# A change to a kernel

A Trainium2 kernel in Tile for eight cores. Each change is traced through the code before it is run; then its result is given, and at the end why.

## The inputs

From the reference program:

~~~python
D_MODEL = 1024
BATCH = 1
SEQ = 512
DEPTH = 1
HEAD_DIM = 64
N_HEADS_NSA = 8
N_KV_NSA = 2
GROUP_NSA = N_HEADS_NSA // N_KV_NSA
N_HEADS_FOX = 8
MIX_WIDTH = (N_HEADS_NSA + N_HEADS_FOX) * HEAD_DIM
NSA_Q_W = N_HEADS_NSA * HEAD_DIM
NSA_KV_W = N_KV_NSA * HEAD_DIM
FOX_W = N_HEADS_FOX * HEAD_DIM
PROJ_SIZES = (NSA_Q_W, NSA_KV_W, NSA_KV_W, NSA_KV_W, NSA_KV_W, NSA_KV_W, NSA_KV_W,
              3 * N_HEADS_NSA, FOX_W, FOX_W, FOX_W, N_HEADS_FOX)
IN_WIDTH = sum(PROJ_SIZES)
D_FF = 2816
D_PLE = 256
ROPE_THETA = 500000.0
ROT_DIM = HEAD_DIM // 4
CMP_BLOCK = 32
CMP_STRIDE = 16
CMP_HIDDEN = 256
SEL_BLOCK = 64
SEL_TOPK = 16
WINDOW = 512
NSA_Q_BLOCK = 32
FOX_Q_BLOCK = 128
FORCED_SCORE = 1e6
EPS = 1e-6
NEG = -1e30
kernel_name = 'hybrid_nsa_fox_macaron_ple'
~~~

The reference program's inputs, by name, type and shape, before any split over the cores:

~~~text
x: bfloat16 [1, 512, 1024]
p: bfloat16 [1, 1, 512, 256]
ffn1_norm: bfloat16 [1, 1024]
ffn1_wg: bfloat16 [1, 1024, 2816]
ffn1_wu: bfloat16 [1, 1024, 2816]
ffn1_wd: bfloat16 [1, 2816, 1024]
mix_norm: bfloat16 [1, 1024]
w_in: bfloat16 [1, 1024, 2848]
b_forget: bfloat16 [1, 8]
q_norm_nsa: bfloat16 [1, 64]
k_norm_cmp: bfloat16 [1, 64]
k_norm_slc: bfloat16 [1, 64]
k_norm_win: bfloat16 [1, 64]
cmp_pos_k: bfloat16 [1, 32, 64]
cmp_pos_v: bfloat16 [1, 32, 64]
cmp_k_w1: bfloat16 [1, 2048, 256]
cmp_k_w2: bfloat16 [1, 256, 64]
cmp_v_w1: bfloat16 [1, 2048, 256]
cmp_v_w2: bfloat16 [1, 256, 64]
q_norm_fox: bfloat16 [1, 64]
k_norm_fox: bfloat16 [1, 64]
out_norm_nsa: bfloat16 [1, 512]
out_norm_fox: bfloat16 [1, 512]
w_out: bfloat16 [1, 1024, 1024]
ffn2_norm: bfloat16 [1, 1024]
ffn2_wg: bfloat16 [1, 1024, 2816]
ffn2_wu: bfloat16 [1, 1024, 2816]
ffn2_wd: bfloat16 [1, 2816, 1024]
ple_gate_norm: bfloat16 [1, 1024]
ple_w_gate: bfloat16 [1, 1024, 1024]
ple_w_proj: bfloat16 [1, 256, 1024]
ple_norm: bfloat16 [1, 1024]
~~~

## The kernel

This version passes the check below. Parts that the changes do not touch are left out, as marked.

~~~python
import numpy as np
import ml_dtypes
import concourse.bass as bass
from concourse import mybir
BF = mybir.dt.bfloat16
F16 = mybir.dt.float16
F32 = mybir.dt.float32
I32 = mybir.dt.int32
AF = mybir.ActivationFunctionType
ALU = mybir.AluOpType
AX = mybir.AxisListType
GROUPS = [list(range(8))]
EPS = 1e-6
MAGIC = 1597463007.0
def input_shard_spec():
    c = ("core_a", "core_b", "hbm")
    return {
        "ffn1_wg": (None, None, c), "ffn1_wu": (None, None, c), "ffn1_wd": (None, c, None),
        "ffn2_wg": (None, None, c), "ffn2_wu": (None, None, c), "ffn2_wd": (None, c, None),
        "p": (None, None, c, None),
    }
def _consts():
    r = np.arange(128)
    eye = np.eye(128)
    causal = np.where(r[None, :] <= r[:, None], 0.0, -1e30)
    blk = ((r[:, None] // 64) == (r[None, :] // 64)).astype(np.float64)
    t = np.arange(512)
    n = np.arange(31)
    mc = np.where(16 * n[None, :] + 31 <= t[:, None], 0.0, -1e30)
    mcq = mc.reshape(4, 128, 31).transpose(1, 0, 2).reshape(128, 124)
    mct = np.zeros((128, 512))
    mct[:31] = mc.T
# ... lines 33 to 52 stand in the diff
    with tc.sbuf_pool(name="wp", bufs=1) as wp, tc.sbuf_pool(name="sp", bufs=1) as sp, \
            tc.sbuf_pool(name="tp", bufs=2) as tp, tc.psum_pool(name="ps", bufs=8) as pp:
        def psum(shape, dt=F32):
            return pp.tile(shape, dt, name="ps", tag="ps")
        def mm(o, l, r, start, stop):
            return T.matmul(o, l, r, start=start, stop=stop)
        x_sb = sp.tile([128, 4, 1024], BF, name="x_sb", tag="xsb")
        xv = ins["x"][0].rearrange("(t p) c -> p t c", p=128)
        for t in range(4):
# ... lines 62 to 69 stand in the diff
        mct = cb[0:31, 1020:1532]
        def load_ffn(nm, chunks):
            wg = wp.tile([128, 8, 352], BF, name=nm + "g")
            wu = wp.tile([128, 8, 352], BF, name=nm + "u", tag="fu")
            wd = wp.tile([128, 3, 1024], BF, name=nm + "d", tag="fd")
            gv = ins[nm + "_wg"][0].rearrange("(t p) c -> p t c", p=128)
            uv = ins[nm + "_wu"][0].rearrange("(t p) c -> p t c", p=128)
            n = 8 // chunks
            for c in range(chunks):
                S.dma_start(out=wg[:, c * n:(c + 1) * n, :], in_=gv[:, c * n:(c + 1) * n, :])
                S.dma_start(out=wu[:, c * n:(c + 1) * n, :], in_=uv[:, c * n:(c + 1) * n, :])
            dv = ins[nm + "_wd"][0]
            S.dma_start(out=wd[:, 0:2, :], in_=dv[0:256, :].rearrange("(t p) c -> p t c", p=128))
            S.dma_start(out=wd[0:96, 2, :], in_=dv[256:352, :])
            return wg, wu, wd
        f1 = load_ffn("ffn1", 4)
        S.dma_start(out=cb[:], in_=cb_d[:, :])
        x64 = wp.tile([64, 1024], BF, name="x64")
        S.dma_start(out=x64[:], in_=ins["x"][0][bass.ds(pid * 64, 64), :])
        def gain_cols(nm, parts=128):
            g = wp.tile([128, 8], BF, name="gc_" + nm)
            S.dma_start(out=g[:], in_=ins[nm][0, :].rearrange("(t p) -> p t", p=128))
# ... lines 92 to 120 stand in the diff
        S.dma_start(out=bfg[:], in_=ins["b_forget"][0, bass.ds(pid, 1)].partition_broadcast(128))
        w1, w2, pos = {}, {}, {}
        w1t = wp.tile([128, 2, 16, 256], BF, name="w1t", tag="w1")
        for si, s in enumerate(("k", "v")):
            w1[s] = w1t[:, si]
            S.dma_start(out=w1[s], in_=ins[f"cmp_{s}_w1"][0].rearrange("(j p) c -> p j c", p=128))
            w2[s] = wp.tile([128, 2, 64], BF, name="w2" + s)
# ... lines 128 to 147 stand in the diff
            i = A.preload_act_table_set(name)
            for u in tables["users"]:
                tc.add_manual_dep(i.ins, u.ins.name, NOSYNC, reason="act table order")
            tables["cur"], tables["users"] = i, []
        def act(o, i_, func, **kw):
            i = A.activation(o, i_, func, **kw)
            if tables["cur"] is not None:
                tc.add_manual_dep(i.ins, tables["cur"].ins.name, NOSYNC, reason="act table order")
            tables["users"].append(i)
            return i
        cnt = [0]
        def newton(v, shape):
            cnt[0] += 1
            tg = f"nw{shape[0]}_{shape[1]}"
            y = tp.tile(shape, F32, name="nwy", tag=tg + "y")
            a = tp.tile(shape, F32, name="nwa", tag=tg + "a")
            yi = y[:].bitcast(I32)
            V.tensor_scalar(yi, v.bitcast(I32), 1, None, op0=ALU.logical_shift_right)
            V.tensor_scalar(yi, yi, -1.0, MAGIC, op0=ALU.mult, op1=ALU.add)
            for _ in range(3):
                V.scalar_tensor_tensor(a[:], y[:], -0.5, y[:], op0=ALU.mult, op1=ALU.mult)
                V.tensor_tensor(a[:], a[:], v, op=ALU.mult)
                V.scalar_tensor_tensor(y[:], a[:], 1.5, y[:], op0=ALU.add, op1=ALU.mult)
            return y
        def bc(ap, axis, shape):
            return ap.unsqueeze(axis).broadcast_to(shape)
        def sigmoid(x, shape, nm):
            y = sp.tile(shape, F32, name=nm)
            V.tensor_scalar(y[:], x, -40.0, None, op0=ALU.max)
            act(y[:], y[:], AF.Exp, scale=-1.0)
            act(y[:], y[:], AF.Ln, bias=1.0)
            act(y[:], y[:], AF.Exp, scale=-1.0)
            return y
        eps_t = wp.tile([128, 1], F32, name="eps_t")
        P.memset(eps_t[:], EPS)
        def rsqrt(v, scale, shape):
            tg = f"rq{shape[0]}_{shape[1]}"
            y = tp.tile(shape, F32, name="rqy", tag=tg)
            act(y[:], v, AF.Ln, bias=eps_t[0:shape[0], :], scale=scale)
            act(y[:], y[:], AF.Exp, scale=-0.5)
            return y
        def scaled_and_ss(hps, gain, mat):
            n = 8 // len(hps)
            ss = psum([128, 64])
            hgs = []
            for c, h in enumerate(hps):
                sq = tp.tile([128, n * 64], BF, name="sq")
                A.activation(sq[:], h, AF.Square)
                hg = tp.tile([128, n, 64], F32, name="hg")
                V.tensor_tensor(hg[:], h.rearrange("p (d t) -> p d t", d=n), bc(gain[:, c * n:(c + 1) * n], 2, [128, n, 64]), op=ALU.mult)
                hgs.append(hg)
                for d in range(n):
                    mm(ss[:], mat, sq[:, d * 64:(d + 1) * 64], c == 0 and d == 0, c == len(hps) - 1 and d == n - 1)
            return hgs, ss
        def normed(hps, gain, odt, nm, mat=None, scale=1.0 / 1024):
            hgs, ss = scaled_and_ss(hps, gain, ones if mat is None else mat)
            R = rsqrt(ss[:], scale, [128, 64])
            res = []
            for c, hg in enumerate(hgs):
                n = hg.shape[1]
                a = sp.tile([128, n, 64], odt, name=f"{nm}_{c}")
                V.tensor_tensor(a[:], hg[:], bc(R[:], 1, [128, n, 64]), op=ALU.mult)
                res.append(a)
            return res
        def gather(a, nm):
            nch = len(a)
            n = 8 // nch
            recv = [sp.tile([128, 8, n * 64], a[0].dtype, name=f"{nm}r{c}", tag=f"ag{c}") for c in range(nch)]
            with tc.collective(replica_groups=GROUPS, shared_outs=[r[:] for r in recv], sems=nch) as cc:
                incs = [cc.remote_dma_broadcast_einops(recv[c][:], a[c][:].rearrange("p d t -> p (d t)"),
                                                       remote_sem=cc.sems[c], repeat="R p f -> S p R f") for c in range(nch)]
                for c in range(nch):
                    cc.wait_inc(cc.sems[c], incs[c], acquire=[recv[c][:]])
            return [recv[d // n][:, :, (d % n) * 64:(d % n + 1) * 64] for d in range(8)]
        FT = [128, 128, 96]
        def ffn(rhs, wts, resid, nm, nch=2):
# ... lines 224 to 237 stand in the diff
                m = FT[ft]
                g, u = gu[ft, 0][0:m, :], gu[ft, 1][0:m, :]
                th = tp.tile([128, 512], F32, name="th")
                act(th[0:m, :], g, AF.Tanh, scale=0.5)
                s = tp.tile([128, 512], F32, name="sl")
# ... lines 243 to 251 stand in the diff
                up(2, d)
            glu(2)
            if nm == "f1":
                preload("natural_log_exp_and_others")
            n = 8 // nch
# ... lines 257 to 273 stand in the diff
                for c in range(nch):
                    cc.wait_inc(cc.sems[c], incs[c], acquire=[recv[c][:]])
            hs = []
            for c in range(nch):
                h = psum([128, n * 64])
                for i, rt in enumerate(resid[c]):
                    mm(h[:], ident, rt, i == 0, False)
                for s in range(8):
                    mm(h[:], qident, recv[c][:, s, :], False, s == 7)
                hs.append(h[:])
            return hs
        def hilo(hs, nm):
            res = []
            for c, h in enumerate(hs):
                w_ = 512 // len(hs)
                hi = sp.tile([128, w_], BF, name=f"{nm}hi{c}")
                lo = sp.tile([128, w_], BF, name=f"{nm}lo{c}")
                A.copy(hi[:], h)
                V.tensor_tensor(lo[:], h, hi[:], op=ALU.subtract)
# ... lines 293 to 310 stand in the diff
            T.transpose(pt[:, d, :], x64[:, d * 128:(d + 1) * 128], ident[0:64, 0:64])
        V.tensor_copy(xo[:], pt[:].rearrange("p d t -> p (d t)"))
        h1 = ffn([xT[:, d, :] for d in range(8)], f1, [[xo[:, 0:256]], [xo[:, 256:512]]], "f1")
# ... lines 314 to 361 stand in the diff
        V.scalar_tensor_tensor(ab[:], xf[:], -1.0, xf[:], op0=ALU.mult, op1=ALU.max)
        ex = sp.tile([128, 4], F32, name="ex")
        act(ex[:], ab[:], AF.Exp, scale=-1.0)
        ln = sp.tile([128, 4], F32, name="ln")
        act(ln[:], ex[:], AF.Ln, bias=1.0)
# ... lines 367 to 416 stand in the diff
        kr = rsqrt(ks[0:31, :], 1.0 / 64, [31, 1])
        kcn = sp.tile([32, 64], F16, name="kcn")
        V.scalar_tensor_tensor(kcn[0:31, :], cvp[0:31, 0, :], kr[:], gkc[0:31, :], op0=ALU.mult, op1=ALU.mult)
# ... lines 420 to 462 stand in the diff
            mm(sc[:, i, :], qkT[0:64, 0, i * 128:(i + 1) * 128], kcmT[:], False, i == 3)
# ... lines 464 to 532 stand in the diff
        oT = sp.tile([128, 8, 64], BF, name="oT")
        A.copy(oT[:].rearrange("p a b -> p (a b)"), pt[:])
        om = sp.tile([128, 8, 64], BF, name="om")
        with tc.collective(replica_groups=GROUPS, shared_outs=[om[:]], sems=1) as cc:
            inc = cc.remote_dma_broadcast_einops(om[:], oT[:], remote_sem=cc.sems[0], rearrange="R p S f -> S p R f")
            cc.wait_inc(cc.sems[0], inc, acquire=[om[:]])
        (mx,) = normed([om[:].rearrange("p a b -> p (a b)")], gout, F16, "mx", mat=blk, scale=1.0 / 512)
        h2 = []
        for c in range(2):
            hp = psum([128, 256])
            mm(hp[:], ident, h1hl[c][0], True, False)
            mm(hp[:], ident, h1hl[c][1], False, False)
            for d in range(4):
                for r in range(8):
                    mm(hp[:, d * 64:(d + 1) * 64], wo[:, r, (c * 4 + d) * 128:(c * 4 + d + 1) * 128], mx[:, r, :], False, d == 3 and r == 7)
            h2.append(hp[:])
        h2hl = hilo(h2, "h2")
        a2 = normed(h2, gf2, F16, "a2")
        a2T = gather(a2, "a2")
        ptp = psum([128, 2, 64], BF)
        for i in range(2):
            T.transpose(ptp[:, i, :], p64[:, i * 128:(i + 1) * 128], ident[0:64, 0:64])
        pTt = sp.tile([128, 2, 64], BF, name="pTt")
        V.tensor_copy(pTt[:], ptp[:])
        ep = psum([128, 512])
        for d in range(8):
            for i in range(2):
                mm(ep[:, d * 64:(d + 1) * 64], wpp[:, i, d * 128:(d + 1) * 128], pTt[:, i, :], i == 0, i == 1)
        gpnh = sp.tile([128, 8], F32, name="gpnh")
        V.tensor_scalar(gpnh[:], gpn[:], 0.5, None, op0=ALU.mult)
        (e,) = normed([ep[:]], gpnh, F32, "e")
        h3 = ffn(a2T, f2, h2hl, "f2")
        hgs, ss = scaled_and_ss(h3, gpl, ones)
        v3 = tp.tile([128, 64], F32, name="v3")
        V.tensor_scalar(v3[:], ss[:], 1.0 / 1024, EPS, op0=ALU.mult, op1=ALU.add)
        R3 = newton(v3[:], [128, 64])
        a3 = []
        for c in range(2):
            a = sp.tile([128, 4, 64], F16, name=f"a3_{c}")
            V.tensor_tensor(a[:], hgs[c][:], bc(R3[:], 1, [128, 4, 64]), op=ALU.mult)
            a3.append(a)
        for c in range(2):
            zg = psum([128, 256])
            for d in range(4):
                for k in range(8):
                    mm(zg[:, d * 64:(d + 1) * 64], wpg[:, k, (c * 4 + d) * 128:(c * 4 + d + 1) * 128], a3[k // 4][:, k % 4, :], k == 0, k == 7)
            tz = tp.tile([128, 256], F32, name="tz")
            act(tz[:], zg[:], AF.Tanh, scale=0.5)
            ge = tp.tile([128, 256], F32, name="ge")
# ... lines 582 to 584 left out
            pt = psum([64, 4, 128], BF)
            for d in range(4):
                T.transpose(pt[:, d, :], of[:, d * 64:(d + 1) * 64], ident)
            os_ = sp.tile([64, 512], BF, name=f"os{c}")
            A.copy(os_[:], pt[:].rearrange("p a b -> p (a b)"))
            og = (wp if c == 0 else sp).tile([64, 8, 512], BF, name=f"og{c}", tag="wo" if c == 0 else "xsb")
            with tc.collective(replica_groups=GROUPS, shared_outs=[og[:]], sems=1) as cc:
                inc = cc.remote_dma_broadcast_einops(og[:], os_[:], remote_sem=cc.sems[0], repeat="R p f -> S p R f")
                cc.wait_inc(cc.sems[0], inc, acquire=[og[:]])
            S.dma_start(out=out.rearrange("(r p) f -> p r f", p=64)[:, :, c * 512:(c + 1) * 512], in_=og[:])
~~~

## The check

Each version is built for the chip and then run in the instruction-level simulator with its race detector on. The run must end, and the outputs must be finite and agree with the reference within bounds. A version can fail by a data race, a semaphore race, a deadlock, NaN or inf, wrong values, a read of memory that it has not written, or a refusal by the build. The simulator fills memory that was never written with NaN and refuses most reads of bytes that still belong to an earlier tile. Tile gives a tile its slot at its first write; tiles of one tag take their slots in the order in which the code first writes them, while other ready work may be reordered; a deadlock over slots is found when the kernel is built.

## Change 1, to the kernel above

~~~diff
--- before.py
+++ after.py
@@ -33,20 +33,28 @@
     cb = np.concatenate([eye, -eye, np.ones((128, 128)), causal, causal.T, blk, 0.25 * eye, mcq, mct], 1)
     cb = cb.astype(ml_dtypes.bfloat16)
     inv = 500000.0 ** (-np.arange(0, 16, 2) / 16.0)
-    ang = t[:, None].astype(np.float32) * inv[None, :].astype(np.float32)
-    cosx = np.ones((512, 64), np.float32)
-    cosx[:, 0:8] = np.cos(ang)
-    cosx[:, 8:16] = np.cos(ang)
-    sins = np.concatenate([-np.sin(ang), np.sin(ang)], 1)
-    pm = lambda a: a.reshape(4, 128, -1).transpose(1, 0, 2).reshape(128, -1)
-    cf = np.concatenate([np.triu(np.ones((128, 128))), np.ones((128, 128)), pm(cosx), pm(sins)], 1).astype(np.float32)
-    return cb, cf
+    ang = (t[:, None].astype(np.float32) * inv[None, :].astype(np.float32)).T
+    perm = np.zeros((128, 128))
+    cos = np.ones((128, 512))
+    sin = np.zeros((128, 512))
+    for o in (0, 64):
+        for i in range(8):
+            perm[o + 8 + i, o + i] = 1.0
+            perm[o + i, o + 8 + i] = 1.0
+        cos[o:o + 8] = np.cos(ang)
+        cos[o + 8:o + 16] = np.cos(ang)
+        sin[o:o + 8] = np.sin(ang)
+        sin[o + 8:o + 16] = -np.sin(ang)
+    c16 = np.concatenate([perm, eye[:, 64:128], perm[:, 64:128], cos, sin], 1).astype(np.float16)
+    cf = np.concatenate([np.triu(np.ones((128, 128))), np.ones((128, 128))], 1).astype(np.float32)
+    return cb, cf, c16
 def kernel(tc, ins, outs):
     nc = tc.nc
     V, A, P, T, S = nc.vector, nc.scalar, nc.gpsimd, nc.tensor, nc.sync
-    cb_np, cf_np = _consts()
+    cb_np, cf_np, c16_np = _consts()
     cb_d = nc.inline_tensor(cb_np, name="cbf")
     cf_d = nc.inline_tensor(cf_np, name="cff")
+    c16_d = nc.inline_tensor(c16_np, name="c16d")
     id16_d = nc.inline_tensor(np.eye(128).astype(np.float16), name="id16")
     pid = S.partition_id()
     out = outs[0][0]
@@ -62,8 +70,8 @@
             S.dma_start(out=x_sb[:, t, :], in_=xv[:, t, :])
         id16 = wp.tile([128, 128], F16, name="id16s")
         S.dma_start(out=id16[:], in_=id16_d[:, :])
-        g1row = wp.tile([128, 1024], BF, name="g1row")
-        S.dma_start(out=g1row[:], in_=ins["ffn1_norm"][0, :].partition_broadcast(128))
+        gf1 = wp.tile([128, 8], BF, name="gc_f1")
+        S.dma_start(out=gf1[:], in_=ins["ffn1_norm"][0, :].rearrange("(t p) -> p t", p=128))
         cb = wp.tile([128, cb_np.shape[1]], BF, name="cb")
         ident, negid, ones, cmask, cmaskT, blk, qident = [cb[:, i * 128:(i + 1) * 128] for i in range(7)]
         mcq = cb[:, 896:1020]
@@ -92,29 +100,36 @@
             return g
         gmix = gain_cols("mix_norm")
         w = ins["w_in"][0]
-        win = wp.tile([128, 8, 644], BF, name="win")
+        win = wp.tile([128, 8, 708], BF, name="win")
         def wpiece(col, src, n):
             S.dma_start(out=win[:, :, col:col + n], in_=src.rearrange("(t p) c -> p t c", p=128))
         def kvsrc(i):
             return w[:, 512 + i * 128:512 + (i + 1) * 128][:, bass.ds((pid // 4) * 64, 64)]
-        wpiece(320, w[:, bass.ds(1280 + pid * 3, 3)], 3)
-        wpiece(323, w[:, bass.ds(2840 + pid, 1)], 1)
-        for col, i in ((0, 0), (64, 1), (128, 3), (192, 5)):
-            wpiece(col, kvsrc(i), 64)
-        wpiece(256, w[:, bass.ds(2328 + pid * 64, 64)], 64)
-        wpiece(324, w[:, bass.ds(pid * 64, 64)], 64)
-        wpiece(388, w[:, bass.ds(1304 + pid * 64, 64)], 64)
-        wpiece(452, kvsrc(2), 64)
-        wpiece(516, w[:, bass.ds(1816 + pid * 64, 64)], 64)
-        wpiece(580, kvsrc(4), 64)
+        wpiece(0, w[:, bass.ds(pid * 64, 64)], 64)
+        wpiece(64, w[:, bass.ds(1304 + pid * 64, 64)], 64)
+        wpiece(128, kvsrc(2), 64)
+        wpiece(192, w[:, bass.ds(1816 + pid * 64, 64)], 64)
+        wpiece(256, kvsrc(4), 64)
+        wpiece(320, kvsrc(0), 64)
+        wpiece(384, kvsrc(1), 64)
+        wpiece(512, kvsrc(3), 64)
+        wpiece(576, kvsrc(5), 64)
+        wpiece(640, w[:, bass.ds(2328 + pid * 64, 64)], 64)
+        wpiece(704, w[:, bass.ds(1280 + pid * 3, 3)], 3)
+        wpiece(707, w[:, bass.ds(2840 + pid, 1)], 1)
+        P.tensor_copy(win[:, :, 448:512], win[:, :, 384:448])
         cf = wp.tile([128, cf_np.shape[1]], F32, name="cf")
         S.dma_start(out=cf[:], in_=cf_d[:, :])
         triu, onesf = cf[:, 0:128], cf[:, 128:256]
-        cosx = cf[:, 256:512].rearrange("p (t d) -> p t d", t=4)
-        sins = cf[:, 512:576].rearrange("p (t d) -> p t d", t=4)
-        gh = wp.tile([128, 5, 64], BF, name="gh")
-        for i, nm in enumerate(("q_norm_nsa", "q_norm_fox", "k_norm_slc", "k_norm_fox", "k_norm_win")):
-            S.dma_start(out=gh[:, i, :], in_=ins[nm][0, :].partition_broadcast(128))
+        c16 = wp.tile([128, c16_np.shape[1]], F16, name="c16")
+        S.dma_start(out=c16[:], in_=c16_d[:, :])
+        perm, shift, shiftp = c16[:, 0:128], c16[:, 128:192], c16[:, 192:256]
+        cos2, sin2 = c16[:, 256:768], c16[:, 768:1280]
+        gh = wp.tile([128, 3], BF, name="gh")
+        for i, (a, b) in enumerate((("q_norm_nsa", "q_norm_fox"), ("k_norm_slc", "k_norm_fox"), ("k_norm_win", None))):
+            for o, nm in ((0, a), (64, b)):
+                if nm:
+                    S.dma_start(out=gh[o:o + 64, i:i + 1], in_=ins[nm][0, :].rearrange("(p o) -> p o", o=1))
         gkc = wp.tile([32, 64], BF, name="gkc")
         S.dma_start(out=gkc[0:31, :], in_=ins["k_norm_cmp"][0, :].partition_broadcast(31))
         bfg = wp.tile([128, 1], BF, name="bfg")
@@ -128,20 +143,6 @@
             S.dma_start(out=w2[s][:], in_=ins[f"cmp_{s}_w2"][0].rearrange("(j p) c -> p j c", p=128))
             pos[s] = wp.tile([128, 16], BF, name="pos" + s)
             S.dma_start(out=pos[s][:], in_=ins[f"cmp_pos_{s}"][0].rearrange("(j a) d -> (a d) j", a=2))
-        gout = wp.tile([128, 8], BF, name="gout")
-        S.dma_start(out=gout[0:64, :], in_=ins["out_norm_nsa"][0, :].rearrange("(r p) -> p r", p=64))
-        S.dma_start(out=gout[64:128, :], in_=ins["out_norm_fox"][0, :].rearrange("(r p) -> p r", p=64))
-        wo = wp.tile([128, 8, 1024], BF, name="wo", tag="wo")
-        S.dma_start(out=wo[0:64], in_=ins["w_out"][0][0:512, :].rearrange("(r p) c -> p r c", p=64))
-        S.dma_start(out=wo[64:128], in_=ins["w_out"][0][512:1024, :].rearrange("(r p) c -> p r c", p=64))
-        gf2 = gain_cols("ffn2_norm")
-        f2 = load_ffn("ffn2", 1)
-        gpl = gain_cols("ple_gate_norm")
-        gpn = gain_cols("ple_norm")
-        wpp = wp.tile([128, 2, 1024], BF, name="wpp")
-        S.dma_start(out=wpp[:], in_=ins["ple_w_proj"][0].rearrange("(t p) c -> p t c", p=128))
-        p64 = wp.tile([64, 256], BF, name="p64")
-        S.dma_start(out=p64[:], in_=ins["p"][0, 0])
         NOSYNC = mybir.DependencyInfo(mybir.DependencyClass.NoSync, mybir.DependencyReason.DATA)
         tables = {"cur": None, "users": []}
         def preload(name):
@@ -224,14 +225,16 @@
             wg, wu, wd = wts
             hid = sp.tile([128, 3, 512], BF, name=nm + "hid", tag="hid")
             gu = {}
-            def up(ft, d):
+            def up(ft, d, h=None):
                 m = FT[ft]
                 for k, wt in ((0, wg), (1, wu)):
-                    if d == 0:
+                    if (ft, k) not in gu:
                         gu[ft, k] = psum([128, 512])
                     r = rhs[d]
                     o = gu[ft, k][0:m, :]
-                    if len(r.shape) == 3:
+                    if h is not None:
+                        o, r = o[:, h * 256:(h + 1) * 256], r[:, h * 256:(h + 1) * 256]
+                    elif len(r.shape) == 3:
                         o = o.rearrange("p (a b) -> p a b", a=8)
                     mm(o, wt[:, d, ft * 128:ft * 128 + m], r, d == 0, d == 7)
             def glu(ft):
@@ -243,9 +246,10 @@
                 V.scalar_tensor_tensor(s[0:m, :], th[0:m, :], 1.0, g, op0=ALU.add, op1=ALU.mult)
                 V.tensor_tensor(hid[0:m, ft, :], s[0:m, :], u, op=ALU.mult)
             preload("exp_and_others")
-            for d in range(8):
-                up(0, d)
-                up(1, d)
+            for h in ((0, 1) if nm == "f1" else (None,)):
+                for d in range(8):
+                    up(0, d, h)
+                    up(1, d, h)
             glu(0)
             glu(1)
             for d in range(8):
@@ -257,17 +261,19 @@
             send = [sp.tile([128, 8, n, 64], BF, name=f"{nm}s{c}", tag=f"snd{c}") for c in range(nch)]
             recv = [sp.tile([128, 8, n * 64], BF, name=f"{nm}v{c}", tag=f"rcv{c}") for c in range(nch)]
             for c in range(nch):
-                for i in range(n):
-                    d = c * n + i
-                    o = psum([128, 512])
-                    for ft in range(3):
-                        m = FT[ft]
-                        mm(o[:], wd[0:m, ft, d * 128:(d + 1) * 128], hid[0:m, ft, :], ft == 0, ft == 2)
-                    ov = o[:].rearrange("p (r t) -> p r t", r=8)
-                    if d % 2 == 0:
-                        A.copy(send[c][:, :, i, :], ov)
-                    else:
-                        V.tensor_copy(send[c][:, :, i, :], ov)
+                os_ = [psum([128, 512]) for _ in range(n)]
+                for fts in ((0, 1), (2,)):
+                    for i in range(n):
+                        d = c * n + i
+                        for ft in fts:
+                            m = FT[ft]
+                            mm(os_[i][:], wd[0:m, ft, d * 128:(d + 1) * 128], hid[0:m, ft, :], ft == 0, ft == 2)
+                        if ft == 2:
+                            ov = os_[i][:].rearrange("p (r t) -> p r t", r=8)
+                            if d % 2 == 0:
+                                A.copy(send[c][:, :, i, :], ov)
+                            else:
+                                V.tensor_copy(send[c][:, :, i, :], ov)
             with tc.collective(replica_groups=GROUPS, shared_outs=[r[:] for r in recv], sems=nch) as cc:
                 incs = [cc.remote_dma_broadcast_einops(recv[c][:], send[c][:].rearrange("p r n t -> p r (n t)"),
                                                        remote_sem=cc.sems[c], rearrange="R p S f -> S p R f") for c in range(nch)]
@@ -293,18 +299,25 @@
                 res.append([hi[:], lo[:]])
             return res
         preload("natural_log_exp_and_others")
+        warm = wp.tile([128, 512], BF, name="warm")
+        P.memset(warm[:], 0.0)
+        def heat(n):
+            o = psum([128, 512])
+            for _ in range(n):
+                mm(o[:], warm[:, 0:128], warm[:], True, True)
+        heat(20)
         xT = sp.tile([128, 8, 512], F16, name="xT", tag="xT")
         for t in range(4):
-            junk = tp.tile([128, 1024], BF, name="junk")
+            junk = tp.tile([128, 1024], BF, name="junk", tag="sl")
             ssx = tp.tile([128, 1], F32, name="ssx")
             A.activation(junk[:], x_sb[:, t, :], AF.Square, accum_out=ssx[:])
             rx = rsqrt(ssx[:], 1.0 / 1024, [128, 1])
-            xn = tp.tile([128, 1024], F16, name="xn")
-            V.scalar_tensor_tensor(xn[:], x_sb[:, t, :], rx[:], g1row[:], op0=ALU.mult, op1=ALU.mult)
+            xn = tp.tile([128, 1024], F16, name="xn", tag="th")
+            V.tensor_scalar(xn[:], x_sb[:, t, :], rx[:], None, op0=ALU.mult)
             pt = psum([128, 8, 128], F16)
             for d in range(8):
                 T.transpose(pt[:, d, :], xn[:, d * 128:(d + 1) * 128], id16[:])
-            A.copy(xT[:, :, t * 128:(t + 1) * 128], pt[:])
+            V.tensor_tensor(xT[:, :, t * 128:(t + 1) * 128], pt[:], bc(gf1[:], 2, [128, 8, 128]), op=ALU.mult)
         xo = sp.tile([128, 512], BF, name="xo")
         pt = psum([128, 8, 64], BF)
         for d in range(8):
@@ -314,48 +327,181 @@
         h1hl = hilo(h1, "h1")
         a1 = normed(h1, gmix, F16, "a1")
         aT = gather(a1, "a1")
-        ghf = sp.tile([128, 5, 64], F32, name="ghf")
-        P.tensor_scalar(ghf[:, 0:2, :], gh[:, 0:2, :], 0.125, None, op0=ALU.mult)
-        P.tensor_copy(ghf[:, 2:5, :], gh[:, 2:5, :])
-        tabA = sp.tile([128, 4, 5, 64], F32, name="tabA")
-        tabB = sp.tile([128, 4, 3, 16], F32, name="tabB")
-        for t in range(4):
-            P.tensor_copy(tabA[:, t, :, :], ghf[:])
-            P.tensor_tensor(tabA[:, t, 0::2, 0:16], ghf[:, 0::2, 0:16], bc(cosx[:, t, 0:16], 1, [128, 3, 16]), op=ALU.mult)
-            P.tensor_tensor(tabB[:, t, :, 0:8], ghf[:, 0::2, 8:16], bc(sins[:, t, 0:8], 1, [128, 3, 8]), op=ALU.mult)
-            P.tensor_tensor(tabB[:, t, :, 8:16], ghf[:, 0::2, 0:8], bc(sins[:, t, 8:16], 1, [128, 3, 8]), op=ALU.mult)
+        cosA = wp.tile([128, 512], F16, name="cosA")
+        sinA = wp.tile([128, 512], F16, name="sinA")
+        P.tensor_copy(cosA[0:64, :], cos2[0:64, :])
+        P.memset(cosA[64:128, :], 1.0)
+        P.tensor_copy(sinA[0:64, :], sin2[0:64, :])
+        P.memset(sinA[64:128, :], 0.0)
+        ghf = sp.tile([128, 3], F32, name="ghf")
+        P.tensor_scalar(ghf[:, 0:1], gh[:, 0:1], 0.125, None, op0=ALU.mult)
+        P.tensor_copy(ghf[:, 1:2], gh[:, 1:2])
+        P.memset(ghf[64:128, 2:3], 1.0)
+        P.tensor_copy(ghf[0:64, 2:3], gh[0:64, 2:3])
+        ctab = wp.tile([128, 3, 512], F16, name="ctab")
+        stab = wp.tile([128, 3, 512], F16, name="stab")
+        for g in range(3):
+            P.tensor_scalar(ctab[:, g, :], (cosA[:] if g < 2 else cos2), ghf[:, g:g + 1], None, op0=ALU.mult)
+            P.tensor_scalar(stab[:, g, :], (sinA[:] if g < 2 else sin2), ghf[:, g:g + 1], None, op0=ALU.mult)
         bfc = sp.tile([128, 1], F32, name="bfc")
         P.tensor_copy(bfc[:], bfg[:])
+        vv = sp.tile([128, 4, 3, 65], BF, name="vv")
+        P.memset(vv[:, :, :, 64:65], 1.0)
+        vcm = sp.tile([32, 65], BF, name="vcm")
+        P.memset(vcm[:], 1.0)
+        aF = sp.tile([128, 8, 512], F16, name="aF", tag="xT")
+        cps_ = []
+        for d in range(8):
+            cps_.append(V.tensor_copy(aF[:, d, :].rearrange("p (r t) -> p r t", r=8), aT[d]))
+        SYNC = mybir.DependencyInfo(mybir.DependencyClass.Sync, mybir.DependencyReason.DATA)
+        def gated(**kw):
+            i = S.dma_start(**kw)
+            tc.add_manual_dep(i.ins, cps_[7].ins.name, SYNC, reason="load behind the exchange")
+            return i
+        gout = wp.tile([128, 8], BF, name="gout")
+        gated(out=gout[0:64, :], in_=ins["out_norm_nsa"][0, :].rearrange("(r p) -> p r", p=64))
+        gated(out=gout[64:128, :], in_=ins["out_norm_fox"][0, :].rearrange("(r p) -> p r", p=64))
+        wo = wp.tile([128, 8, 1024], BF, name="wo", tag="wo")
+        gated(out=wo[0:64], in_=ins["w_out"][0][0:512, :].rearrange("(r p) c -> p r c", p=64))
+        gated(out=wo[64:128], in_=ins["w_out"][0][512:1024, :].rearrange("(r p) c -> p r c", p=64))
+        gf2 = gain_cols("ffn2_norm")
+        f2 = load_ffn("ffn2", 1)
+        gpl = gain_cols("ple_gate_norm")
+        gpn = gain_cols("ple_norm")
+        wpp = wp.tile([128, 2, 1024], BF, name="wpp")
+        gated(out=wpp[:], in_=ins["ple_w_proj"][0].rearrange("(t p) c -> p t c", p=128))
+        p64 = wp.tile([64, 256], BF, name="p64")
+        gated(out=p64[:], in_=ins["p"][0, 0])
+        G = [psum([128, 512]) for _ in range(4)]
+        def proj(g, d):
+            mm(G[g][:].rearrange("p (a b) -> p a b", a=8), win[:, d, g * 128:(g + 1) * 128], aT[d], d == 0, d == 7)
+        for d in range(4):
+            for g in range(4):
+                proj(g, d)
+        qkT = sp.tile([128, 3, 512], F16, name="qkT")
+        kcT = {k: sp.tile([128, 512], BF, name="kcT" + k) for k in ("k", "v")}
+        pre = {}
+        def post1(g):
+            zs = tp.tile([128, 512], F16, name="zs")
+            A.copy(zs[:], G[g][:])
+            t1 = sp.tile([128, 512], F16, name=f"t1{g}")
+            t2 = sp.tile([128, 512], F16, name=f"t2{g}")
+            sq = sp.tile([128, 512], BF, name=f"sqz{g}")
+            V.tensor_tensor(sq[:], zs[:], zs[:], op=ALU.mult)
+            V.tensor_tensor(t1[:], zs[:], ctab[:, g, :], op=ALU.mult)
+            V.tensor_tensor(t2[:], zs[:], stab[:, g, :], op=ALU.mult)
+            pre[g] = (sq, t1, t2)
+        def post2(g):
+            sq, t1, t2 = pre[g]
+            ss = psum([128, 512])
+            mm(ss[:], blk, sq[:], True, True)
+            ro = psum([128, 512])
+            mm(ro[:], id16[:], t1[:], True, False)
+            mm(ro[:], perm, t2[:], False, True)
+            m = 128 if g < 2 else 64
+            R = rsqrt(ss[:], 1.0 / 64, [128, 512])
+            V.tensor_tensor(qkT[0:m, g, :], ro[0:m, :], R[0:m, :], op=ALU.mult)
+            if g == 2:
+                lo = psum([64, 512])
+                mm(lo[:], shift, t1[:], True, False)
+                mm(lo[:], shiftp, t2[:], False, True)
+                V.tensor_copy(kcT["k"][64:128, 0:511], ro[64:128, 1:512])
+                A.copy(kcT["k"][0:64, :], lo[:])
+        for g in range(4):
+            for d in range(4, 8):
+                proj(g, d)
+            if g < 3:
+                post1(g)
+            if g == 2:
+                post2(0)
+        V.tensor_copy(kcT["v"][0:64, :], G[3][0:64, :])
+        A.copy(kcT["v"][64:128, 0:511], G[3][64:128, 1:512])
+        post2(1)
+        gafl = sp.tile([128, 4, 4], F32, name="gafl")
+        def vproj(c):
+            z = psum([128, 2, 196])
+            for i in range(2):
+                t = 2 * c + i
+                for d in range(8):
+                    mm(z[:, i, :], aF[:, d, t * 128:(t + 1) * 128], win[:, d, 512:708], d == 0, d == 7)
+            V.tensor_copy(gafl[:, 2 * c:2 * c + 2, :], z[:, :, 192:196])
+            A.copy(vv[:, 2 * c:2 * c + 2, :, 0:64], z[:, :, 0:192].rearrange("p t (a b) -> p t a b", a=3))
+        vproj(0)
+        post2(2)
+        vproj(1)
+        mall = sp.tile([128, 4, 4], F32, name="mall")
+        dg = sp.tile([128, 4, 4, 128], BF, name="dg")
+        units = {
+            "s": (qkT[0:64, 0, :], qkT[0:64, 1, :], 0),
+            "w": (qkT[0:64, 0, :], qkT[0:64, 2, :], 1),
+            "f": (qkT[64:128, 0, :], qkT[64:128, 1, :], 2),
+        }
+        pTall = sp.tile([128, 3, 4, 512], BF, name="pTall", tag="xsb")
+        oab = sp.tile([128, 4, 2, 64], BF, name="oab")
+        acc = sp.tile([128, 4, 64], F32, name="oacc")
+        crow = sp.tile([3, 512], BF, name="crow")
+        ncol = sp.tile([128, 4], F32, name="ncol")
+        def diag(u):
+            V.tensor_tensor(dg[:, u], bc(negid, 1, [128, 4, 128]), bc(mall[:, u, :], 2, [128, 4, 128]), op=ALU.mult)
+        def scores(u):
+            qT, kT, ui = units[u]
+            for i in range(4):
+                sp_ = psum([128, 512])
+                n = 128 * (i + 1)
+                mm(sp_[:, 0:n], qT[:, i * 128:(i + 1) * 128], kT[:, 0:n], True, False)
+                if u == "f":
+                    mm(sp_[:, 0:n], ones[0:3, :], crow[:, 0:n], False, False)
+                mm(sp_[:, n - 128:n], ident, cmask, False, True)
+                V.tensor_reduce(mall[:, ui, i:i + 1], sp_[:, 0:n], axis=AX.X, op=ALU.max)
+            diag(ui)
+        def probs(u):
+            qT, kT, ui = units[u]
+            for j in range(4):
+                st = psum([128, 512])
+                n = 512 - 128 * j
+                mm(st[:, 0:n], kT[:, j * 128:(j + 1) * 128], qT[:, j * 128:512], True, False)
+                mm(st[:, 0:n], ones, dg[:, ui, j:4, :].rearrange("p a b -> p (a b)"), False, False)
+                mm(st[:, 0:128], ident, cmaskT, False, True)
+                bias = ncol[:, j:j + 1] if u == "f" else 0.0
+                act(pTall[:, ui, j, j * 128:512], st[:, 0:n], AF.Exp, bias=bias)
+        def merge(u, O):
+            rc = tp.tile([128, 4], F32, name="rc")
+            if u == "f":
+                V.reciprocal(rc[:], O[:, :, 64])
+                V.tensor_tensor(oab[:, :, 1, :], O[:, :, 0:64], bc(rc[:], 2, [128, 4, 64]), op=ALU.mult)
+                return
+            k = "csw".index(u)
+            V.tensor_scalar(rc[:], O[:, :, 64], 1e-30, None, op0=ALU.max)
+            V.reciprocal(rc[:], rc[:])
+            V.tensor_tensor(rc[:], sg[:, :, k], rc[:], op=ALU.mult)
+            if u == "c":
+                V.tensor_tensor(acc[:], O[:, :, 0:64], bc(rc[:], 2, [128, 4, 64]), op=ALU.mult)
+            else:
+                t2 = tp.tile([128, 4, 64], F32, name="t2m")
+                V.tensor_tensor(t2[:], O[:, :, 0:64], bc(rc[:], 2, [128, 4, 64]), op=ALU.mult)
+                P.tensor_tensor(acc[:] if u == "s" else oab[:, :, 0, :], acc[:], t2[:], op=ALU.add)
+        def values(u):
+            qT, kT, ui = units[u]
+            O = psum([128, 4, 65])
+            for i in range(4):
+                for j in range(i + 1):
+                    mm(O[:, i, :], pTall[:, ui, j, i * 128:(i + 1) * 128], vv[:, j, ui, :], j == 0, j == i)
+            merge(u, O[:])
+        scores("s")
         posb = sp.tile([128, 4, 1], F32, name="posb")
-        pb = psum([128, 4])
+        pb = psum([128, 4, 32])
         for si, s in enumerate(("k", "v")):
             for m in range(2):
                 for j in range(16):
-                    mm(pb[:, si * 2 + m:si * 2 + m + 1], w1[s][:, j, m * 128:(m + 1) * 128], pos[s][:, j:j + 1], j == 0, j == 15)
-        V.tensor_copy(posb[:].rearrange("p a b -> p (a b)"), pb[:])
-        vv = sp.tile([128, 4, 3, 65], BF, name="vv")
-        P.memset(vv[:, :, :, 64:65], 1.0)
-        kvc = sp.tile([128, 4, 4, 64], BF, name="kvc")
-        gafl = sp.tile([128, 4, 4], F32, name="gafl")
-        aF = sp.tile([128, 8, 512], F16, name="aF", tag="xT")
-        for d in range(8):
-            V.tensor_copy(aF[:, d, :].rearrange("p (r t) -> p r t", r=8), aT[d])
-        def lhs(d, t):
-            return aF[:, d, t * 128:(t + 1) * 128]
-        for t in range(4):
-            z = psum([128, 324])
-            for d in range(8):
-                mm(z[:], lhs(d, t), win[:, d, 0:324], d == 0, d == 7)
-            V.tensor_copy(gafl[:, t, :], z[:, 320:324])
-            A.copy(vv[:, t, :, 0:64], z[:, 128:320].rearrange("p (a b) -> p a b", a=3))
-            A.copy(kvc[:, t, :, :].rearrange("p (a b) c -> p a b c", a=2),
-                   bc(z[:, 0:128].rearrange("p (a b) -> p a b", a=2), 2, [128, 2, 2, 64]))
-            ra = tp.tile([128, 16], F32, name="ra")
-            rb = tp.tile([128, 16], F32, name="rb")
-            V.tensor_tensor(ra[:], z[:, 0:16], cosx[:, t, 0:16], op=ALU.mult)
-            V.tensor_tensor(rb[:, 0:8], z[:, 8:16], sins[:, t, 0:8], op=ALU.mult)
-            V.tensor_tensor(rb[:, 8:16], z[:, 0:8], sins[:, t, 8:16], op=ALU.mult)
-            V.tensor_tensor(kvc[:, t, 0:2, 0:16], bc(ra[:], 1, [128, 2, 16]), bc(rb[:], 1, [128, 2, 16]), op=ALU.add)
+                    mm(pb[:, si * 2 + m, 0:31], w1[s][:, j, m * 128:(m + 1) * 128], kcT[s][:, 2 * j:2 * j + 481:16], j == 0, j == 15)
+                for j in range(16):
+                    mm(pb[:, si * 2 + m, 31:32], w1[s][:, j, m * 128:(m + 1) * 128], pos[s][:, j:j + 1], j == 0, j == 15)
+        V.tensor_copy(posb[:], pb[:, :, 31:32])
+        hb = sp.tile([128, 4, 31], F32, name="hb")
+        V.tensor_tensor(hb[:], pb[:, :, 0:31], posb[:].broadcast_to([128, 4, 31]), op=ALU.add)
+        wpg = wp.tile([128, 8, 1024], BF, name="wpg", tag="w1")
+        gated(out=wpg[:], in_=ins["ple_w_gate"][0].rearrange("(t p) c -> p t c", p=128))
+        scores("w")
         xf = sp.tile([128, 4], F32, name="xf")
         V.tensor_scalar(xf[:], gafl[:, :, 3], bfc[:], None, op0=ALU.add)
         ab = sp.tile([128, 4], F32, name="ab")
@@ -367,50 +513,34 @@
         mn = sp.tile([128, 4], F32, name="mn")
         V.tensor_scalar(mn[:], xf[:], 0.0, -1.0, op0=ALU.min, op1=ALU.mult)
         nlf = sp.tile([128, 4], F32, name="nlf")
-        V.tensor_tensor(nlf[:], ln[:], mn[:], op=ALU.add)
+        P.tensor_tensor(nlf[:], ln[:], mn[:], op=ALU.add)
         sg = sigmoid(gafl[:, :, 0:3], [128, 4, 3], "sg")
         cps = psum([128, 4])
         mm(cps[:], triu, nlf[:], True, False)
         for t in range(3):
             mm(cps[:, t + 1:4], onesf, nlf[:, t:t + 1].broadcast_to([128, 3 - t]), False, t == 2)
-        ncol = sp.tile([128, 4], F32, name="ncol")
-        V.tensor_copy(ncol[:], cps[:])
+        A.copy(ncol[:], cps[:])
         c3 = sp.tile([128, 4, 3], BF, name="c3")
         res = sp.tile([128, 4], F32, name="cres")
-        V.tensor_copy(c3[:, :, 0], ncol[:])
-        V.tensor_tensor(res[:], ncol[:], c3[:, :, 0], op=ALU.subtract)
-        V.tensor_copy(c3[:, :, 1], res[:])
-        V.tensor_tensor(c3[:, :, 2], res[:], c3[:, :, 1], op=ALU.subtract)
+        P.tensor_copy(c3[:, :, 0], ncol[:])
+        P.tensor_tensor(res[:], ncol[:], c3[:, :, 0], op=ALU.subtract)
+        P.tensor_copy(c3[:, :, 1], res[:])
+        P.tensor_tensor(c3[:, :, 2], res[:], c3[:, :, 1], op=ALU.subtract)
+        probs("s")
         crp = psum([128, 4, 128], BF)
         for t in range(4):
             T.transpose(crp[0:3, t, :], c3[:, t, :], ident)
-        crow = sp.tile([3, 512], BF, name="crow")
-        V.tensor_copy(crow[:], crp[0:3].rearrange("p a b -> p (a b)"))
-        kcT = {}
-        for si, s in enumerate(("k", "v")):
-            pt = psum([128, 512], BF)
-            for t in range(4):
-                T.transpose(pt[:, t * 128:(t + 1) * 128], kvc[:, t, 2 * si:2 * si + 2, :].rearrange("p a b -> p (a b)"), ident)
-            kcT[s] = sp.tile([128, 512], BF, name="kcT" + s)
-            V.tensor_copy(kcT[s][0:64, :], pt[0:64, :])
-            A.copy(kcT[s][64:128, 0:511], pt[64:128, 1:512])
-        hidp = psum([128, 4, 31])
-        for si, s in enumerate(("k", "v")):
-            for m in range(2):
-                for j in range(16):
-                    mm(hidp[:, si * 2 + m, :], w1[s][:, j, m * 128:(m + 1) * 128], kcT[s][:, 2 * j:2 * j + 481:16], j == 0, j == 15)
-        hb = sp.tile([128, 4, 31], F32, name="hb")
-        V.tensor_tensor(hb[:], hidp[:], posb[:].broadcast_to([128, 4, 31]), op=ALU.add)
+        A.copy(crow[:], crp[0:3].rearrange("p a b -> p (a b)"))
         ht = sigmoid(hb[:], [128, 4, 31], "ht")
         hs = sp.tile([128, 4, 31], BF, name="hs")
-        V.tensor_tensor(hs[:], ht[:], hb[:], op=ALU.mult)
+        P.tensor_tensor(hs[:], ht[:], hb[:], op=ALU.mult)
+        scores("f")
+        probs("w")
         cvp = psum([32, 2, 64])
         for si, s in enumerate(("k", "v")):
             for m in range(2):
                 mm(cvp[0:31, si, :], hs[:, si * 2 + m, :], w2[s][:, m, :], m == 0, m == 1)
-        vcm = sp.tile([32, 65], BF, name="vcm")
-        P.memset(vcm[:], 1.0)
-        V.tensor_copy(vcm[0:31, 0:64], cvp[0:31, 1, :])
+        A.copy(vcm[0:31, 0:64], cvp[0:31, 1, :])
         kj = sp.tile([32, 64], F32, name="kj")
         ks = sp.tile([32, 1], F32, name="ks")
         A.activation(kj[0:31, :], cvp[0:31, 0, :], AF.Square, accum_out=ks[0:31, :])
@@ -420,43 +550,7 @@
         pt = psum([64, 32], F16)
         T.transpose(pt[:, 0:31], kcn[0:31, :], id16[0:31, 0:31])
         kcmT = sp.tile([64, 31], F16, name="kcmT")
-        V.tensor_copy(kcmT[:], pt[:, 0:31])
-        wpg = wp.tile([128, 8, 1024], BF, name="wpg", tag="w1")
-        S.dma_start(out=wpg[:], in_=ins["ple_w_gate"][0].rearrange("(t p) c -> p t c", p=128))
-        qk = sp.tile([128, 4, 6, 64], F16, name="qk")
-        P.memset(qk[:, :, 5, :], 0.0)
-        ss5 = sp.tile([128, 4, 5], F32, name="ss5")
-        qkT = sp.tile([128, 3, 512], F16, name="qkT")
-        for t in range(4):
-            z = psum([128, 5, 64])
-            for d in range(8):
-                mm(z[:].rearrange("p a b -> p (a b)"), lhs(d, t), win[:, d, 324:644], d == 0, d == 7)
-            sq5 = tp.tile([128, 5, 64], F32, name="sq5", tag="junk")
-            A.activation(sq5[:], z[:], AF.Square)
-            V.tensor_reduce(ss5[:, t, :], sq5[:], axis=AX.X, op=ALU.add)
-            zA = tp.tile([128, 5, 64], F32, name="zA")
-            V.tensor_tensor(zA[:], z[:], tabA[:, t], op=ALU.mult)
-            zb = tp.tile([128, 3, 16], F32, name="zb")
-            V.tensor_tensor(zb[:, :, 0:8], z[:, 0::2, 8:16], tabB[:, t, :, 0:8], op=ALU.mult)
-            V.tensor_tensor(zb[:, :, 8:16], z[:, 0::2, 0:8], tabB[:, t, :, 8:16], op=ALU.mult)
-            V.tensor_tensor(zA[:, 0::2, 0:16], zA[:, 0::2, 0:16], zb[:], op=ALU.add)
-            r5 = rsqrt(ss5[:, t, :], 1.0 / 64, [128, 5])
-            V.tensor_tensor(qk[:, t, 0:5, :], zA[:], bc(r5[:], 2, [128, 5, 64]), op=ALU.mult)
-            pt = psum([128, 3, 128], F16)
-            for i in range(3):
-                T.transpose(pt[:, i, :], qk[:, t, 2 * i:2 * i + 2, :].rearrange("p a b -> p (a b)"), id16[:])
-            A.copy(qkT[:, :, t * 128:(t + 1) * 128], pt[:])
-        mall = sp.tile([128, 4, 4], F32, name="mall")
-        dg = sp.tile([128, 4, 4, 128], BF, name="dg")
-        units = {
-            "s": (qkT[0:64, 0, :], qkT[0:64, 1, :], 0, 0),
-            "w": (qkT[0:64, 0, :], qkT[0:64, 2, :], 1, 1),
-            "f": (qkT[64:128, 0, :], qkT[64:128, 1, :], 2, 2),
-        }
-        def diag(u):
-            V.tensor_tensor(dg[:, u], bc(negid, 1, [128, 4, 128]), bc(mall[:, u, :], 2, [128, 4, 128]), op=ALU.mult)
-        pTall = sp.tile([128, 3, 4, 512], BF, name="pTall", tag="xsb")
-        O = {}
+        A.copy(kcmT[:], pt[:, 0:31])
         sc = psum([128, 4, 31])
         mm(sc[:].rearrange("p a b -> p (a b)"), ident, mcq, True, False)
         for i in range(4):
@@ -464,69 +558,20 @@
         V.tensor_reduce(mall[:, 3, :], sc[:], axis=AX.X, op=ALU.max)
         V.tensor_scalar(mall[:, 3, :], mall[:, 3, :], -1e29, None, op0=ALU.max)
         diag(3)
+        probs("f")
         sct = psum([32, 512])
         mm(sct[0:31, :], kcmT[:], qkT[0:64, 0, :], True, False)
         mm(sct[0:31, :], ident[0:31, 0:31], mct, False, False)
         mm(sct[0:31, :], ones[:, 0:31], dg[:, 3].rearrange("p a b -> p (a b)"), False, True)
         pc = sp.tile([32, 512], BF, name="pc")
         act(pc[0:31, :], sct[0:31, :], AF.Exp)
-        O["c"] = psum([128, 4, 65])
+        Oc = psum([128, 4, 65])
         for i in range(4):
-            mm(O["c"][:, i, :], pc[0:31, i * 128:(i + 1) * 128], vcm[0:31, :], True, True)
-        def scores(u):
-            qT, kT, vi, ui = units[u]
-            for i in range(4):
-                sp_ = psum([128, 512])
-                n = 128 * (i + 1)
-                mm(sp_[:, 0:n], qT[:, i * 128:(i + 1) * 128], kT[:, 0:n], True, False)
-                if u == "f":
-                    mm(sp_[:, 0:n], ones[0:3, :], crow[:, 0:n], False, False)
-                mm(sp_[:, n - 128:n], ident, cmask, False, True)
-                V.tensor_reduce(mall[:, ui, i:i + 1], sp_[:, 0:n], axis=AX.X, op=ALU.max)
-            diag(ui)
-        def probs(u):
-            qT, kT, vi, ui = units[u]
-            for j in range(4):
-                st = psum([128, 512])
-                n = 512 - 128 * j
-                mm(st[:, 0:n], kT[:, j * 128:(j + 1) * 128], qT[:, j * 128:512], True, False)
-                mm(st[:, 0:n], ones, dg[:, ui, j:4, :].rearrange("p a b -> p (a b)"), False, False)
-                mm(st[:, 0:128], ident, cmaskT, False, True)
-                bias = ncol[:, j:j + 1] if u == "f" else 0.0
-                act(pTall[:, ui, j, j * 128:512], st[:, 0:n], AF.Exp, bias=bias)
-        def values(u):
-            qT, kT, vi, ui = units[u]
-            O[u] = psum([128, 4, 65])
-            for i in range(4):
-                for j in range(i + 1):
-                    mm(O[u][:, i, :], pTall[:, ui, j, i * 128:(i + 1) * 128], vv[:, j, vi, :], j == 0, j == i)
-        scores("s")
-        scores("w")
-        probs("s")
-        scores("f")
+            mm(Oc[:, i, :], pc[0:31, i * 128:(i + 1) * 128], vcm[0:31, :], True, True)
+        merge("c", Oc[:])
         values("s")
-        probs("w")
         values("w")
-        probs("f")
         values("f")
-        oab = sp.tile([128, 4, 2, 64], BF, name="oab")
-        acc = sp.tile([128, 4, 64], F32, name="oacc")
-        for k, u in enumerate(("c", "s", "w")):
-            sm = tp.tile([128, 4], F32, name="sm")
-            V.tensor_scalar(sm[:], O[u][:, :, 64], 1e-30, None, op0=ALU.max)
-            rc = tp.tile([128, 4], F32, name="rc")
-            V.reciprocal(rc[:], sm[:])
-            V.tensor_tensor(rc[:], sg[:, :, k], rc[:], op=ALU.mult)
-            if k == 0:
-                V.tensor_tensor(acc[:], O[u][:, :, 0:64], bc(rc[:], 2, [128, 4, 64]), op=ALU.mult)
-            else:
-                t2 = tp.tile([128, 4, 64], F32, name="t2")
-                V.tensor_tensor(t2[:], O[u][:, :, 0:64], bc(rc[:], 2, [128, 4, 64]), op=ALU.mult)
-                dst = acc[:] if k == 1 else oab[:, :, 0, :]
-                V.tensor_tensor(dst, acc[:], t2[:], op=ALU.add)
-        rcf = tp.tile([128, 4], F32, name="rcf")
-        V.reciprocal(rcf[:], O["f"][:, :, 64])
-        V.tensor_tensor(oab[:, :, 1, :], O["f"][:, :, 0:64], bc(rcf[:], 2, [128, 4, 64]), op=ALU.mult)
         pt = psum([128, 512], BF)
         for t in range(4):
             T.transpose(pt[:, t * 128:(t + 1) * 128], oab[:, t].rearrange("p a b -> p (a b)"), ident)
~~~

### Trace

1. The diff, in order.
- `_consts`: cos/sin become [128,512] feature-major; new `perm`, `c16` (F16); `cf` shrinks to 256 columns.
- `gf1` [128,8] replaces `g1row`.
- `win` goes from 644 to 708 columns, reordered, with a Pool copy 384:448 -> 448:512; new tiles `c16`, `gh` [128,3].
- Loads of `gout`, `wo`, ffn2, `wpp`, `p64` move later, several `gated`.
- `up` takes halves `h`; `os_` holds four PSUM tiles per chunk.
- `heat`; `junk`/`xn` take tags `sl`/`th`; the gain moves into the `xT` write.
- The projection becomes `G[0..3]`, `post1`, `post2`, `vproj`; `pb` gains hidden columns; `merge` replaces the closing loop; some small operations move to ACT or Pool.

2. Constants. `c16` has 128+64+64+512+512 = 1280 columns, and the slices 0:128, 128:192, 192:256, 256:768, 768:1280 agree. Is the rotation sign kept? `perm[o+8+i, o+i]` makes output i take t2 at 8+i, whose table is -sin times that source's gain. Output 8+i takes t2 at i with +sin. The removed code gave z_i·cos - z_{8+i}·sin and z_{8+i}·cos + z_i·sin, with the source's gain on the cross term. These match.

3. `win`. Pieces: 0 q_nsa, 64 q_fox, 128 kvsrc(2), 192 k_fox, 256 kvsrc(4), 320 kvsrc(0), 384 kvsrc(1), its copy at 448, 512 kvsrc(3), 576 kvsrc(5), 640 fox v, 704:707 gates, 707 forget. All 708 columns are written before use. G0 is (q_nsa, q_fox), G1 (k_slc, k_fox), G2 (k_win, k_cmp), G3 (v_cmp, v_cmp). `z[:, :, 192:196]` is columns 704:708 and `vv` order s, w, f is kept.

4. Gains. `gh[64:128, 2]` is never loaded; does anything read it? `P.tensor_scalar(ghf[:, 0:1]...)` and the column 1 copy read filled columns, `P.memset(ghf[64:128, 2:3], 1.0)` fills the rest, and the last copy reads `gh[0:64, 2:3]` only. k_cmp therefore gets gain 1 and rotation, as the removed `ra`/`rb` code gave. `cosA`/`sinA` rows 64:128 are 1 and 0, so fox q and k are unrotated. No unwritten byte is read.

5. Halved `up`. Does the start of h=1 damage h=0? By the PSUM page of the Trainium skill, a first matmul clears bits of the whole bank on its quadrants, but not data. For h=0 the trips d=0..7 end on columns 0:256 before h=1, d=0 starts columns 256:512 in that bank. Columns 0:256 receive no more additions, so the sums stand. For f2, `h` is None and the 3-D view is used as before. `(ft,k) not in gu` creates each tile once.

6. `xT` write. pt is F16 in PSUM and gf1 is SBUF: one PSUM input on VectorE. `gf1[p,t]` is norm[t·128+p], and xT[p,d,·] is feature d·128+p, so the gain lands on the right feature. xn is 1024·2 = 2048 B, th 512·4 = 2048 B; junk and s are also 2048 B.

7. PSUM slots, eight for tag `ps`. f1: four gu tiles, consumed by glu(0) and glu(1), then two, consumed by glu(2), then four `os_`. In the down loop the last `ft` of (0,1) is 1, so no copy; in (2,) it is 2 and each bank is copied out. Chunk 1 takes four more, and every one is read within its own chunk.
   Projection: G holds four; post2(0) adds ss and ro, which makes six at most. Its t1 and R come from ACT and DVE work on G0 written earlier. G3 is read before post2(1). post2(2) uses ss, ro, lo; `vproj` one; `scores` and `probs` one per trip. Each O is merged before the next. No tile needs a slot whose last reader comes later in the code.

8. `heat`: `warm` is set by Pool first, 20 matmuls write one bank, and nothing reads it. Its release follows the matmuls.

9. `post2` shapes. `mm(lo[:], shift, t1)` yields t1 rows 64..127 on 0..63; `shiftp` adds the rotated rows, so lo equals ro[64:128]. kcT["k"][64:128] takes columns 1:512 into 0:511. Is column 511 of the upper half read? The slice `2*j:2*j+481:16` at j=0 touches 0..480, at j=7 14..494, at j=15 30..510. Never 511. kcT["v"] has the same shape from G3. `qkT[0:m, g, :]` leaves rows 64:128 of g=2 unset; units read only 0:64 of it.
   The product has ro in PSUM and R in SBUF, which VectorE allows.

10. `pb` [128,4,32] is 512 B in one bank. For each (si,m), 31 columns finish with j=15, then column 31 starts its own group; the clear touches bits only. `posb` reads column 31 and `hb` adds it to 0:31, the former hidden plus position. `vproj`: 2·196·4 = 1568 B, i=0 closed before i=1.

11. `gated`: the dependency points at `cps_[7]`, with argument order matching the passing `add_manual_dep(i.ins, u.ins.name, ...)`. Could the SP queue wait for ever? `cps_[7]` needs aT from the exchange traced earlier and the freed xT slot, neither needing these loads. `wpg` shares tag `w1` and is emitted after the `pb` matmuls, the last readers of w1t. Its wait ends before the next exchange is needed.

12. Late readers. `crow` is copied by ACT before `scores("f")`. `ncol` is written from cps before `probs("f")`. `sg` precedes `merge("c")`, which sets acc; `merge("s")` adds into it and `merge("w")` writes oab[:, :, 0]. `merge("f")` writes oab[:, :, 1]. Pool operands (c3, res, nlf, hs, acc, t2m) are all SBUF, and PSUM copies sit on ACT or DVE. Pool chains such as c3 to res stay on the same partitions, hence the same Q7 core. Ln and Exp both run under `natural_log_exp_and_others` until the second ffn's preload.

13. Space, as a difference in bytes. wp: -2048+1024-1280-634+16+2560+1024+2048+6144 = +8854. sp: about -12356+9216 = -3140. tp, two buffers: about 2·(-6772+4096) = -5352. Net about +360 B, small growth over a building version.

14. Precision. zs, t1 and t2 are F16 and the squares BF16, summed in fp32; rounding of the squares averages over 64 terms. The cross-rotation uses F16 matmuls with 0/1 weights, which add nothing beyond the input rounding.

15. Nothing traced fails. The riskiest access is the read of kcT at upper-half columns up to 510, closed by the writes `[64:128, 0:511]`; next is the gated SP queue, closed by `cps_[7]` depending only on earlier work. The forecast is that the version passes, with residual risk in space padding and the manual dependency.

Verdict before the run: it passes the check (chance of passing: 82 in 100).

### Result

The version passed the check.

## Why change 1 passed

A near version read memory that it had not written, or went out of bounds:

~~~text
concourse.bass_interp.WorkerFailure: Worker process crashed during simulation: 1 (exit code 1), 2 (exit code 1), 3 (exit code 1), 4 (exit code 1), 5 (exit code 1), 6 (exit code 1), 7 (exit code 1), 8 (exit code 1)
Worker 1 raised RuntimeError: Attempt to read data for sbuf tensor qkT_568 (id: 87) accessed memory that's partially uninitialized
(The other workers' errors are in this exception's `raised`, and on stderr.)
~~~

From that version to this one:

~~~diff
--- before.py
+++ after.py
@@ -337,5 +337,11 @@
         P.tensor_scalar(ghf[:, 0:1], gh[:, 0:1], 0.125, None, op0=ALU.mult)
         P.tensor_copy(ghf[:, 1:2], gh[:, 1:2])
+        P.memset(ghf[64:128, 2:3], 1.0)
         P.tensor_copy(ghf[0:64, 2:3], gh[0:64, 2:3])
+        ctab = wp.tile([128, 3, 512], F16, name="ctab")
+        stab = wp.tile([128, 3, 512], F16, name="stab")
+        for g in range(3):
+            P.tensor_scalar(ctab[:, g, :], (cosA[:] if g < 2 else cos2), ghf[:, g:g + 1], None, op0=ALU.mult)
+            P.tensor_scalar(stab[:, g, :], (sinA[:] if g < 2 else sin2), ghf[:, g:g + 1], None, op0=ALU.mult)
         bfc = sp.tile([128, 1], F32, name="bfc")
         P.tensor_copy(bfc[:], bfg[:])
@@ -383,6 +389,6 @@
             sq = sp.tile([128, 512], BF, name=f"sqz{g}")
             V.tensor_tensor(sq[:], zs[:], zs[:], op=ALU.mult)
-            V.tensor_tensor(t1[:], zs[:], (cosA if g < 2 else cos2)[:], op=ALU.mult)
-            V.tensor_tensor(t2[:], zs[:], (sinA if g < 2 else sin2)[:], op=ALU.mult)
+            V.tensor_tensor(t1[:], zs[:], ctab[:, g, :], op=ALU.mult)
+            V.tensor_tensor(t2[:], zs[:], stab[:, g, :], op=ALU.mult)
             pre[g] = (sq, t1, t2)
         def post2(g):
@@ -395,5 +401,5 @@
             m = 128 if g < 2 else 64
             R = rsqrt(ss[:], 1.0 / 64, [128, 512])
-            V.scalar_tensor_tensor(qkT[0:m, g, :], ro[0:m, :], ghf[0:m, g:g + 1], R[0:m, :], op0=ALU.mult, op1=ALU.mult)
+            V.tensor_tensor(qkT[0:m, g, :], ro[0:m, :], R[0:m, :], op=ALU.mult)
             if g == 2:
                 lo = psum([64, 512])
@@ -424,8 +430,4 @@
         post2(2)
         vproj(1)
-        dbt = sp.tile([128, 1536], BF, name="dbt", tag="w1")
-        V.tensor_copy(dbt[:], qkT[:].rearrange("p a b -> p (a b)"))
-        S.dma_start(out=out[0:384, :].rearrange("(p a) c -> p (a c)", a=3)[:, 0:1536], in_=dbt[:])
-        return
         mall = sp.tile([128, 4, 4], F32, name="mall")
         dg = sp.tile([128, 4, 4, 128], BF, name="dg")
~~~

A place easy to break is `qkT`, tile [128, 3, 512]. For g = 2, `post2` sets m = 64, and `V.tensor_tensor(qkT[0:m, g, :], ro[0:m, :], R[0:m, :], op=ALU.mult)` leaves partitions 64 to 127 of block 2 unwritten. This holds because no reader touches them: `"w"` takes `qkT[0:64, 2, :]`, `"f"` takes rows 64:128 of blocks 0 and 1 only, and the compression scores take `qkT[0:64, 0, ...]`. The upper half of `ro` goes to `kcT["k"]` instead.

The near version shows the rule, which the check and the message state: a version can fail by a read of bytes that it has not written. After `vproj(1)` it held `V.tensor_copy(dbt[:], qkT[:].rearrange("p a b -> p (a b)"))`, all three blocks over all 128 partitions. That takes in the unwritten half, and the message names `qkT_568` as "partially uninitialized". The message gives no instruction, but in the code before that version's `return` this copy is the only read of `qkT`, so it is the read that was refused. Both versions write only `0:m`. Removing the debug copy and its `return` is what cleared it. The other differing lines fold the gain into `ctab` and `stab`; they leave the written rows of `qkT` the same.

The trace in hindsight. The forecast was right. Step 9 decided it: "leaves rows 64:128 of g=2 unset; units read only 0:64 of it".

False, without effect: step 7, "Its t1 and R come from ACT and DVE work on G0". `R = rsqrt(ss[:], ...)` reads `ss`, which the matmul with `blk` writes inside `post2`. Also false without effect: step 11 calls the exchange "traced earlier", but no earlier step traces it; the diff leaves `gather` unchanged.

Step 13 recounts: +8854, -3140, -5352, net +362 B. Step 14 rests on a guess, as no bounds are printed; the pass settles that and step 15's space and dependency doubts for the checker. Step 12 covers the c3 to res chain but not `P.memset(cosA[64:128, :], 1.0)` before the 128-row `ctab` product. There the cores differ, and the Trainium skill's GPSIMD page asks for a wait; whether one is generated is not shown, and the chip was not run.

To carry over. When a projection is rebuilt so that a shared tile is written on only part of its partitions, list every later read of that tile, debug copies included, and compare its partition and block range with the written one.
